# A change to a kernel

A Trainium2 kernel in Tile. Each change is traced through the code before it is run; then its result is given, and at the end why.

## The inputs

From the reference program:

~~~python
D_MODEL = 1024
BATCH = 1
SEQ = 1024
DEPTH = 2
CHUNK = 64
POOL_WINDOWS = (2, 4, 8, 16)
POOL_GROUPS = len(POOL_WINDOWS)
D_POOL = D_MODEL // 2
POOL_GW = D_POOL // POOL_GROUPS
D_CONV = D_MODEL // 2
CONV_WIDTH = 31
D_IN_EVEN = D_POOL + 2 * D_CONV
D_MIX_EVEN = D_POOL + D_CONV
SGU_LEN = 2 * CHUNK
SGU_HEADS = 4
D_SGU = D_MODEL
SGU_HD = D_SGU // SGU_HEADS
D_FF = 2816
FFN_CONV_WIDTH = 3
N_EVEN = (DEPTH + 1) // 2
N_ODD = DEPTH // 2
EPS = 1e-6
kernel_name = "pool_conformer_sgu_convffn_hybrid"
_first_inputs = setup_inputs
~~~

The reference program's inputs, by name, type and shape:

~~~text
x: float32 [1, 1024, 1024]
ev_w_in: float32 [1, 1024, 1536]
ev_pool_w: float32 [1, 4, 128, 128]
ev_pool_scale: float32 [1, 512]
ev_conv_w: float32 [1, 31, 512]
ev_conv_b: float32 [1, 512]
ev_cn_g: float32 [1, 512]
ev_cn_b: float32 [1, 512]
ev_w_out: float32 [1, 1024, 1024]
od_w_in: float32 [1, 1024, 2048]
od_vn_g: float32 [1, 1024]
od_vn_b: float32 [1, 1024]
od_w_s: float32 [1, 4, 128, 128]
od_b_s: float32 [1, 4, 128]
od_w_out: float32 [1, 1024, 1024]
ffn_w_up: float32 [2, 1024, 5632]
ffn_conv_w: float32 [2, 3, 5632]
ffn_conv_b: float32 [2, 5632]
ffn_w_down: float32 [2, 2816, 1024]
mix_norm_g: float32 [2, 1024]
ffn_norm_g: float32 [2, 1024]
final_norm_g: float32 [1024]
~~~

## The kernel

This version passes the check below. Parts that the changes do not touch are left out, as marked.

~~~python
from contextlib import ExitStack, contextmanager, nullcontext
import numpy as np
import concourse.bass as bass
import concourse.tile as tile
from concourse import mybir
from concourse._compat import with_exitstack
from concourse.masks import make_identity
F32 = mybir.dt.float32
F32R = mybir.dt.float32r
BF16 = mybir.dt.bfloat16
AF = mybir.ActivationFunctionType
ALU = mybir.AluOpType
PSUM = bass.MemoryType.PSUM
P = 128
D = 1024
S = 1024
HS = S // 2
KT = D // P
DP = 512
WINDOWS = (2, 4, 8, 16)
CW = 31
DFF = 2816
NF = DFF // P
NB = 2
PAD = 32
NSIDE = (9, 6, 8, 12)
LEAD = 6
LN0 = (36, 10, 4)
# ... lines 29 to 35 stand in the diff
for _name, _w in (
    ("mix_g", 2 * KT),
    ("ffn_g", 2 * KT),
    ("fin_g", KT),
    ("pool_scale", 4),
    ("conv_w", 4 * CW),
    ("conv_b", 4),
    ("cn_g", 4),
    ("cn_b", 4),
    ("vn_g", KT),
    ("vn_b", KT),
    ("fconv_w", 2 * 3 * 2 * NF),
    ("fconv_b", 2 * 2 * NF),
):
    COLS[_name] = _n
    _n += _w
NCOLS = _n
@with_exitstack
def trunk_kernel(ctx: ExitStack, tc: tile.TileContext, a: dict, out: bass.AP):
    nc = tc.nc
    xT, cols_d = a["xT"], a["cols"]
    const = ctx.enter_context(tc.tile_pool(name="const", bufs=1))
    xpool = ctx.enter_context(tc.tile_pool(name="xpool", bufs=1))
    actp = ctx.enter_context(tc.tile_pool(name="actp", bufs=28))
    npool = ctx.enter_context(tc.tile_pool(name="npool", bufs=2))
    tiny = ctx.enter_context(tc.tile_pool(name="tiny", bufs=2))
    now = {}
    @contextmanager
    def stage(name, psum):
        with (
            tc.tile_pool(name=name, bufs=1, reuse_waits="tile") as mp,
            tc.tile_pool(name=f"ps_{name}", bufs=psum, space=PSUM, reuse_waits="tile") as pp,
        ):
            now.update(mp=mp, pp=pp)
            yield mp
    def ps(name):
        return now["pp"].tile([P, HS], F32, tag="pp", name=name)
    def ps2(name):
        return [ps(f"{name}_{h}") for h in range(2)]
    def width(h):
        return HS if h < 2 else HS // 2
    def half(h):
        lo = h * HS if h < 2 else HS + (h - 2) * HS // 2
        return slice(lo, lo + width(h))
    pend = []
    def later(n, fn):
        pend.append([n, fn])
    def tick(n=1):
        for p in pend:
            p[0] -= n
        while True:
            due = [p for p in pend if p[0] <= 0]
            if not due:
                return
            pend.remove(due[0])
            due[0][1]()
    zero = const.tile([P, HS], BF16, name="zero")
    nc.vector.memset(zero, 0.0)
# ... lines 94 to 105 left out
    nc.scalar.activation(table, ones, AF.Sigmoid)
# ... lines 107 to 109 left out
    def col(name, i):
        c = COLS[name] + i
        return cols[:, c : c + 1]
    def split(src, H, L, leng=None):
        made = nc.scalar.copy(H, src)
        (leng or nc.gpsimd).tensor_tensor(L, src, H.bitcast(F32), op=ALU.subtract)
        return made
    def load_split(src_ap, shape, name, leng=None):
        mp = now["mp"]
        raw = mp.tile(shape, F32, tag="wr", name=f"r_{name}", bufs=2)
        nc.sync.dma_start(raw, src_ap)
        H = mp.tile(shape, F32R, tag="wh", name=f"H_{name}", bufs=4)
        L = mp.tile(shape, F32R, tag="wh", name=f"L_{name}", bufs=4)
        split(raw, H, L, leng)
        return H, L
    def wtile(w_d, name, leng=None):
        return load_split(w_d, [P, KT, P], name, leng=leng)
    def mm3(outs, wH, wL, xs, first, last):
        for o, (xH, xL) in zip(outs, xs):
            nc.tensor.matmul(o, wH, xH, start=first, stop=False)
            nc.tensor.matmul(o, wH, xL, start=False, stop=False)
        for o, (xH, xL) in zip(outs, xs):
            nc.tensor.matmul(o, wL, xH, start=False, stop=last)
        tick(sum(o.shape[-1] for o in outs) / HS)
    def gemm_half(o, W, act, h, ks=range(KT)):
        for k in ks:
            mm3([o], W[0][:, k], W[1][:, k], [act[k][h]], k == 0, k == KT - 1)
    def gemm(W, act, name):
        pt = ps2(f"p_{name}")
        for k in range(KT):
            mm3(pt, W[0][:, k], W[1][:, k], act[k], k == 0, k == KT - 1)
        return pt
    def gemm_pair(Ws, act, name):
        pts = [[None, None] for _ in range(2)]
        for h in range(2):
            for i in range(2):
                pts[i][h] = ps(f"p_{name}{i}_{h}")
                gemm_half(pts[i][h], Ws[i], act, h)
        return pts
    def token_sums(st, srcs):
        for tb in range(srcs[0].shape[-1] // P):
            for i, s in enumerate(srcs):
# ... lines 152 to 158 left out
    def rstd(st, n, scale, name):
        v = tiny.tile([P, n], F32, tag="v", name=f"v_{name}")
        nc.vector.tensor_scalar(v, st[:, :n], scale, EPS, op0=ALU.mult, op1=ALU.add)
        r = tiny.tile([P, n], F32, tag="r", name=f"r_{name}")
        nc.gpsimd.tensor_tensor(r, v, mhalf[:, :n], op=ALU.pow)
        return r
    def bcast(r, name):
        st = ps(f"bc_{name}")
        n = r.shape[-1]
# ... lines 168 to 176 left out
    x = [xpool.tile([P, S], F32, name=f"x{k}") for k in range(KT)]
    class Norm:
        def __init__(self, gname, goff, name, pool=npool, tags=("acc", "sq")):
            self.g, self.off, self.name, self.pool, self.tags = gname, goff, name, pool, tags
            self.acc = [{} for _ in range(4)]
        def feed(self, k, h, eng=nc.vector):
            n = f"{self.name}{k}{h}"
            acc = self.acc[h]
            sq = self.pool.tile([P, width(h)], F32, tag=self.tags[eng in acc], name=f"sq_{n}", bufs=2)
            nc.scalar.activation(sq, x[k][:, half(h)], AF.Square)
            if eng in acc:
                eng.tensor_tensor(acc[eng], acc[eng], sq, op=ALU.add)
            else:
                acc[eng] = sq
        def apply(self, h, fn, d0, d1):
            n = f"{self.name}{h}"
            def stats():
                st = ps(f"st_{n}")
                token_sums(st, list(self.acc[h].values()))
                r = rstd(st, width(h) // P, 1.0 / D, n)
                later(d1, lambda: fn(h, bcast(r, n)))
            later(d0, stats)
        def to(self, act):
            def fn(h, rb):
                for k in range(KT):
                    hf = npool.tile([P, HS], F32, tag="hf", name=f"hf_{self.name}{k}{h}", bufs=3)
                    nc.vector.scalar_tensor_tensor(
                        hf, x[k][:, half(h)], col(self.g, self.off + k), rb, op0=ALU.mult, op1=ALU.mult
                    )
                    H, L = act_half(act, k, h)
                    split(hf, H, L, nc.vector if k % 2 == 0 else nc.gpsimd)
            return fn
    def new_act(n):
        return [[None, None] for _ in range(n)]
    def act_half(act, k, h):
        t = actp.tile([P, 2, HS], F32R, tag="act", name=f"act{k}{h}")
        act[k][h] = [t[:, i] for i in range(2)]
        return act[k][h]
    def out_proj(w_d, act, nxt, fin, name, order=range(KT)):
        for h in range(2):
            for m in range(KT):
                W = wtile(w_d[m], f"{name}{m}_{h}")
                o = ps(f"po_{name}{h}{m}")
                for i, k in enumerate(order):
                    mm3([o], W[0][:, k], W[1][:, k], [act[k][h]], i == 0, i == KT - 1)
# ... lines 222 to 251 stand in the diff
                nc.gpsimd.tensor_tensor(s2, s1, a11, op=ALU.subtract)
            if p == 7:
                s3, s4 = self.sums
# ... lines 255 to 371 stand in the diff
                raws = []
                for part in range(2):
                    r = buf("raw", [P, KT, P], F32, f"r_u{layer}_{part}_{j}")
                    nc.sync.dma_start(r, a["w_up"][layer, part * NF + j])
                    raws.append(r)
# ... lines 377 to 508 stand in the diff
        for c in range(4):
            nc.gpsimd.memset(gl[c][:, :PAD], 0.0)
        y = [[None, None] for _ in range(4)]
        def conv(c, h, acc):
            def src(k):
                o = PAD + h * HS - (CW - 1 - k)
                return gl[c][:, o : o + HS]
            def w(k):
                return col("conv_w", c * CW + k)
            n = f"{c}{h}"
            nc.scalar.activation(acc, src(CW - 1), AF.Identity, bias=col("conv_b", c), scale=w(CW - 1))
            side = None
            for k in range(NSIDE[c]):
                pr = mp.tile([P, HS], F32, tag="pr" if k else "side", name=f"pr{n}_{k}", bufs=2)
                nc.scalar.activation(pr, src(k), AF.Copy, scale=w(k))
                if side is None:
                    side = pr
                else:
                    nc.gpsimd.tensor_tensor(side, side, pr, op=ALU.add)
            for k in range(CW - 2, NSIDE[c] - 1, -1):
                yield nc.vector.scalar_tensor_tensor(acc, src(k), w(k), acc, op0=ALU.mult, op1=ALU.add)
            if h == 0:
                y[c][0] = mp.tile([P, HS], F32, tag="y", name=f"y{c}0", bufs=4)
            else:
                y[c][1] = gl[c][:, PAD + HS :]
            nc.vector.tensor_tensor(y[c][h], acc, side, op=ALU.add)
        def convs(a_, b_, lead=0):
            runs = [conv(*i, ps("pc%d%d" % i)) for i in (a_, b_)]
            for step in range(lead):
                ins = next(runs[0])
            with tc.issue_after(ins.ins) if lead else nullcontext():
                while runs:
                    runs = [r for r in runs if next(r, None) is not None]
        n0 = [Norm("mix_g", 0, "n0"), Norm("mix_g", 0, "n0", mp, ("side", "pr"))]
        h0 = new_act(KT)
        rb = [mp.tile([P, HS], F32, tag="y", name=f"rb{h}", bufs=4) for h in range(2)]
        warm = ps("warm")
        for i in range(WARM):
            nc.tensor.matmul(warm[:, :P], ident, ident, start=True, stop=True)
        first = []
        for h in range(2):
            src = a["ev_in"][4 + 4 * h]
            raw = mp.tile([P, KT, P], F32, tag="wr", name=f"r_first{h}", bufs=2)
            W = [mp.tile([P, KT, P], F32R, tag="wh", name=f"{i}_first{h}", bufs=4) for i in "HL"]
            first.append(W)
            step = 4 if h else 2
            for lo in range(0, KT, step):
                ks = slice(lo, lo + step)
                nc.sync.dma_start(raw[:, ks], src[:, ks])
                last_split = split(raw[:, ks], W[0][:, ks], W[1][:, ks], nc.vector)
                if not h:
                    for k in range(lo, lo + step):
                        nc.sync.dma_start(x[k][:, half(0)], xT[k * P : (k + 1) * P, half(0)])
            if h:
                for k in range(KT):
                    nc.sync.dma_start(x[k][:, half(1)], xT[k * P : (k + 1) * P, half(1)])
        nc.scalar.dma_start(cols, cols_d)
        nc.sync.dma_start(pw, a["pool_w"].rearrange("g c d -> c g d"))
        for h in range(2):
            for k in range(KT):
                xk, g = x[k][:, half(h)], g0[:, k : k + 1]
                H, L = act_half(h0, k, h)
                made = nc.scalar.activation(H, xk, AF.Copy, scale=g)
                nc.vector.scalar_tensor_tensor(L, xk, g, H.bitcast(F32), op0=ALU.mult, op1=ALU.subtract)
        p0 = []
        def have_rb(h, p):
            nc.scalar.copy(rb[h], p)
            if h == 1:
                glu(0, *p0)
        for h in range(2):
            with tc.issue_after((made if h else last_split).ins):
                for k in range(KT):
                    n0[h].feed(k, h, nc.gpsimd if k % 2 and not h else nc.vector)
            n0[h].apply(h, have_rb, N0LAG[h], 3)
        def w_in(f):
            return wtile(a["ev_in"][f], f"win{f}")
        def glu(c, pv, pg):
            for h in range(2):
                g = gl[c][:, PAD + h * HS : PAD + (h + 1) * HS]
                nc.vector.tensor_tensor(g, pg[h], rb[h], op=ALU.mult)
                nc.scalar.activation(g, g, AF.Sigmoid)
                (nc.gpsimd if c else nc.vector).tensor_tensor(g, g, rb[h], op=ALU.mult)
                nc.vector.tensor_tensor(g, pv[h], g, op=ALU.mult)
# ... lines 592 to 595 left out
        def pool_group(g, delay):
            w = WINDOWS[g]
            n = HS + 16
            pz = gemm(w_in(g), h0, f"za{g}")
            pa = actp.tile([P, S], F32, tag="act", name=f"pa{g}")
            for h in range(2):
                u = npool.tile([P, n], F32, tag="hf", name=f"u{g}{h}", bufs=3)
                if h == 0:
                    nc.gpsimd.memset(u[:, :16], 0.0)
                else:
                    nc.vector.tensor_tensor(u[:, :16], pz[0][:, HS - 16 :], rb[0][:, HS - 16 :], op=ALU.mult)
                nc.vector.tensor_tensor(u[:, 16:], pz[h], rb[h], op=ALU.mult)
                s, width = u, 1
                while width < w:
                    t = npool.tile([P, n], F32, tag="acc", name=f"s{g}{h}_{width}")
                    lo = 16 - w + 2 * width
                    nc.gpsimd.tensor_tensor(t[:, lo:], s[:, lo:], s[:, lo - width : n - width], op=ALU.add)
                    s, width = t, 2 * width
                lo = 16
# ... lines 615 to 619 left out
            def mix():
# ... lines 621 to 623 left out
                H, L = [actp.tile([P, S], F32R, tag="act", name=f"ya{i}{g}") for i in "HL"]
# ... lines 625 to 631 left out
        def ln(h, d):
            acc = None
            def center():
# ... lines 635 to 638 left out
                for c in range(4):
# ... lines 640 to 643 left out
                    else:
                        sq = npool.tile([P, HS], F32, tag="sq", name=f"lsq{c}{h}", bufs=2)
# ... lines 646 to 653 left out
            def swish(r):
                rb = bcast(r, f"ln{h}")
                for c in range(4):
# ... lines 657 to 659 left out
                    sg = npool.tile([P, HS], F32, tag="hf", name=f"ysg{c}{h}", bufs=3)
                    nc.scalar.activation(sg, yt, AF.Sigmoid, bias=b)
                    nc.vector.scalar_tensor_tensor(yt, yt, b, sg, op0=ALU.add, op1=ALU.mult)
                    H, L = act_half(yb, c, h)
# ... lines 664 to 668 left out
        def wout(m, ks, name):
            src = a["ev_out"][m : m + 2, :, ks].rearrange("m p k c -> p m k c")
            return load_split(src, [P, 2, 4, P], name)
        def out_ya():
            for m in range(KT):
                if m % 2 == 0:
                    W = wout(m, slice(0, 4), f"evoa{m}")
# ... lines 676 to 680 left out
        def out_yb(h):
            for m in range(KT):
                if m % 2 == 0:
                    W = wout(m, slice(4, 8), f"evob{m}{h}")
# ... lines 685 to 711 left out
    with stage("mix1", 8) as mp:
        bias = mp.tile([P, KT, P], F32, name="bias")
        ws = mp.tile([P, 4, P], F32, name="ws")
        def spatial_weights():
            bs = mp.tile([P, 4, P], F32, tag="wr", name="bs", bufs=2)
# ... lines 717 to 722 left out
            pt = ps("rows")
# ... lines 724 to 726 left out
            for j in range(KT):
                q = slice(j // 2 * P, (j // 2 + 1) * P)
                nc.vector.scalar_tensor_tensor(
                    bias[:, j], pt[:, q], col("vn_b", j), bs[:, j // 2], op0=ALU.mult, op1=ALU.add
                )
        u = []
        def evict_u(j, pt):
            ut = actp.tile([P, S], F32, tag="act", name=f"ut{j}")
            for h in range(2):
                nc.scalar.activation(ut[:, half(h)], pt[h], AF.Gelu)
            u.append(ut)
        Ws = [wtile(a["od_u"][j], f"odu{j}") for j in range(2)]
        for j, pt in enumerate(gemm_pair(Ws, h2, "odu")):
            evict_u(j, pt)
        later(8, spatial_weights)
        for j in range(2, KT):
            evict_u(j, gemm(wtile(a["od_u"][j], f"odu{j}"), h2, f"odu{j}"))
        v = [[None, None] for _ in range(2)]
        def gate_in(h):
            for ch in range(2):
                pts = [ps(f"pv{h}{ch}_{i}") for i in range(4)]
                for k2 in range(4):
                    src = a["od_in"][k2 * 2 * P : (k2 + 1) * 2 * P, D + ch * HS : D + (ch + 1) * HS]
                    H, L = load_split(src.rearrange("(k p) c -> p k c", p=P), [P, 2, HS], f"wv{h}{ch}{k2}")
                    for kk in range(2):
                        k = 2 * k2 + kk
                        aH, aL = h2[k][h]
                        for n in range(4):
                            o = pts[n]
                            tn = slice(n * P, (n + 1) * P)
                            nc.tensor.matmul(o, aH[:, tn], H[:, kk], start=k == 0, stop=False)
                            nc.tensor.matmul(o, aH[:, tn], L[:, kk], start=False, stop=False)
                            nc.tensor.matmul(o, aL[:, tn], H[:, kk], start=False, stop=k == KT - 1)
                            tick()
                vt = mp.tile([P, 4, HS], F32, tag="v", name=f"v{h}{ch}", bufs=3)
# ... lines 762 to 764 left out
            st = tiny.tile([P, 4, 2, 6], F32, tag="bst", name=f"bst{h}", bufs=1)
            mv = tiny.tile([P, 4, 2], F32, tag="bmv", name=f"bmv{h}", bufs=1)
# ... lines 767 to 770 left out
            ve = tiny.tile([P, 4], F32, tag="v", name=f"ve{h}")
            nc.vector.tensor_scalar(ve, mv[:, :, 1], 1.0, EPS, op0=ALU.mult, op1=ALU.add)
            vr = tiny.tile([P, 4], F32, tag="r", name=f"vr{h}")
            nc.gpsimd.tensor_tensor(vr, ve, mhalf, op=ALU.pow)
            for ch in range(2):
                for n in range(4):
                    vt = v[h][ch][:, n]
                    nc.vector.tensor_scalar(
                        vt, vt, mv[:, n, 0:1], vr[:, n : n + 1], op0=ALU.subtract, op1=ALU.mult
                    )
        uv = new_act(KT)
        def spatial(h, j):
            pt = ps(f"psv{h}{j}")
# ... lines 784 to 787 left out
            nc.vector.scalar_tensor_tensor(
                sv, sv, col("vn_g", j), bias[:, j : j + 1].broadcast_to([P, 4, P]), op0=ALU.mult, op1=ALU.add
            )
            ut = u[j][:, half(h)]
            nc.vector.tensor_tensor(ut, pt, ut, op=ALU.mult)
            H, L = act_half(uv, j, h)
            split(ut, H, L, nc.vector if j % 2 == 0 else nc.gpsimd)
        gate_in(0)
        for j in range(KT):
            later(28 + 4 * j, lambda j=j: spatial(0, j))
        gate_in(1)
        tick(1000)
        for j in range(KT):
            later(28 + 4 * j, lambda j=j: spatial(1, j))
        n3 = Norm("ffn_g", KT, "n3")
        h3 = new_sets()
        out_proj(a["od_out"], uv, n3, first_sets(n3, h3), "odo")
    n4 = Norm("fin_g", 0, "n4")
    def final(h, rb):
        def store(k):
            xk = x[k][:, half(h)]
            nc.vector.scalar_tensor_tensor(xk, xk, col("fin_g", k), rb, op0=ALU.mult, op1=ALU.mult)
            nc.sync.dma_start(out[k * P : (k + 1) * P, half(h)], xk)
# ... lines 811 to 821 stand in the diff
    import concourse.bacc as bacc
    from concourse.bass_utils import run_bass_kernel_spmd
    i = {k: np.asarray(v) for k, v in inputs.items()}
    conv_w = i["ev_conv_w"][0].reshape(CW, 4, P).transpose(1, 0, 2)
    cols = [
        i["mix_norm_g"],
        i["ffn_norm_g"],
        i["final_norm_g"],
        i["ev_pool_scale"],
        conv_w,
        i["ev_conv_b"],
        i["ev_cn_g"],
        i["ev_cn_b"],
        i["od_vn_g"],
        i["od_vn_b"],
        i["ffn_conv_w"],
        i["ffn_conv_b"],
    ]
    arrays = {
        "xT": np.ascontiguousarray(i["x"][0].T),
        "cols": np.ascontiguousarray(np.concatenate([_columns(c) for c in cols], axis=1)),
        "ev_in": _tiles(i["ev_w_in"][0]),
        "pool_w": i["ev_pool_w"][0],
        "ev_out": _tiles(i["ev_w_out"][0]),
        "od_in": i["od_w_in"][0],
        "od_u": _tiles(i["od_w_in"][0][:, :D]),
        "wsT": np.ascontiguousarray(i["od_w_s"][0].transpose(2, 0, 1)),
# ... lines 849 to 855 stand in the diff
    aps = {
        k: nc.dram_tensor(f"in_{k}", v.shape, mybir.dt.from_np(v.dtype), kind="ExternalInput").ap()
        for k, v in arrays.items()
    }
    out = nc.dram_tensor("outT", (D, S), F32, kind="ExternalOutput").ap()
    with tile.TileContext(nc, schedule_with_timeline_sim=True) as tc:
        with tc.manual_schedule(engines={mybir.EngineType.PE}):
            trunk_kernel(tc, aps, out)
    r = run_bass_kernel_spmd(nc, [{f"in_{k}": v for k, v in arrays.items()}], core_ids=[0])
    return np.ascontiguousarray(r.results[0]["outT"].T)[None]
~~~

## The check

Each version is built for the chip and then run in the instruction-level simulator with its race detector on. The run must end, and the outputs must be finite and agree with the reference within bounds. A version can fail by a data race, a semaphore race, a deadlock, NaN or inf, wrong values, a read of memory that it has not written, or a refusal by the build. The simulator fills memory that was never written with NaN and refuses most reads of bytes that still belong to an earlier tile. Tile gives a tile its slot at its first write; tiles of one tag take their slots in the order in which the code first writes them, while other ready work may be reordered; a deadlock over slots is found when the kernel is built. The race detector takes semaphore waits and drains, with what follows from them, as order. Queue order serves between TensorE's matmuls and transposes, except in the row-tile case below; on another engine it does not order a compute instruction's write after an earlier compute instruction's read, whatever the distance. It also counts as data races, when nothing orders them, two engines on one PSUM bank and 32-partition quadrant, reads included; two matmuls from different row tiles of one tiling mode into one bank and quadrant; and two Pool instructions in which different Q7 cores both read or both write the same 16 partitions, the cores being counted from each operand's start partition. A wait on an engine's compute instruction covers its earlier compute instructions. Most reads of SBUF or PSUM bytes last written under another tensor's name are refused, padding included.

## Change 1, to the kernel above

~~~diff
--- before.py
+++ after.py
@@ -29,7 +29,7 @@
 LN1 = (8, 10, 5)
 WARM = 9
 N0LAG = (20, 33)
-NORM_LAG = ((8, 10), (6, 3), (7, 2), (0, 0))
+NORM_LAG = ((8, 10), (6, 5))
 EPS = 1e-6
 COLS = {}
 _n = 0
@@ -222,30 +222,41 @@
                 nc.vector.tensor_tensor(x[m][:, half(h)], o, x[m][:, half(h)], op=ALU.add)
                 nxt.feed(m, h)
             nxt.apply(h, fin, *NORM_LAG[h])
-    def new_set():
-        return actp.tile([P, 2, HS], F32R, tag="act", name="set")
     def put_set(sets, p, src, leng):
-        t = new_set()
+        t = actp.tile([P, 2, HS], F32R, tag="act", name="set")
         nc.scalar.copy(t[:, 0], src)
         leng.tensor_tensor(t[:, 1], src, t[:, 0].bitcast(F32), op=ALU.subtract)
         sets[p].append((t[:, 0], t[:, 1]))
-    BUFS = {"raw": 4, "S": 2, "hl": 6, "z": 3}
+    def new_sets():
+        return {p: [] for p in range(1, 8)}
+    UP_BUFS = {"raw": 4, "hl": 8, "z": 3}
+    DOWN_BUFS = {"raw": 10, "S": 4, "hl": 7}
     def buf(tag, shape, dtype, name):
-        if tag == "m":
-            return npool.tile(shape, dtype, tag="hf", name=name, bufs=3)
-        return now["mp"].tile(shape, dtype, tag=tag, name=name, bufs=BUFS[tag])
+        return now["mp"].tile(shape, dtype, tag=tag, name=name, bufs=now["bufs"][tag])
+    def hf_tile(name):
+        return npool.tile([P, HS], F32, tag="hf", name=name, bufs=3)
+    def matmul3(o, H, L, xH, xL, first, last):
+        nc.tensor.matmul(o, H, xH, start=first, stop=False, skip_group_check=True)
+        nc.tensor.matmul(o, H, xL, start=False, stop=False, skip_group_check=True)
+        nc.tensor.matmul(o, L, xH, start=False, stop=last, skip_group_check=True)
     class Quad:
-        def __init__(self, name, load, nk, sets, evict):
-            self.name, self.nk, self.sets, self.evict = name, nk, sets, evict
+        def __init__(self, name, load, sets, evict):
+            self.name, self.sets, self.evict = name, sets, evict
             self.load, self.a, self.sums = load, None, None
-        def operand(self, p):
+        def blocks(self):
             if self.a is None:
                 self.a = self.load()
-            a11, a12, a21, a22 = self.a
-            n = self.name
-            w = [P, self.nk, P]
+            return self.a
+        def parts(self, src, name):
+            t = buf("hl", [P, 2, 4 * P], F32R, f"w{name}_{self.name}")
+            H, L = [t[:, i].rearrange("p (k c) -> p k c", c=P) for i in range(2)]
+            nc.scalar.copy(H, src)
+            nc.gpsimd.tensor_tensor(L, src, H.bitcast(F32), op=ALU.subtract)
+            return H, L
+        def operand(self, p):
+            a11, a12, a21, a22 = self.blocks()
             if p == 5:
-                s = buf("S", [P, 2, self.nk * P], F32, f"S_{n}")
+                s = buf("hl", [P, 2, 4 * P], F32, f"S_{self.name}")
                 self.sums = [s[:, i].rearrange("p (k c) -> p k c", c=P) for i in range(2)]
                 s1, s2 = self.sums
                 nc.gpsimd.tensor_tensor(s1, a21, a22, op=ALU.add)
@@ -255,117 +266,118 @@
                 nc.gpsimd.tensor_tensor(s3, a11, a21, op=ALU.subtract)
                 nc.gpsimd.tensor_tensor(s4, a12, s4, op=ALU.subtract)
             src = {1: a11, 2: a12, 4: a22}[p] if p in (1, 2, 4) else self.sums[{5: 0, 6: 1, 7: 0, 3: 1}[p]]
-            t = buf("hl", [P, 2, self.nk * P], F32R, f"w{p}_{n}")
-            H, L = [t[:, i].rearrange("p (k c) -> p k c", c=P) for i in range(2)]
-            nc.scalar.copy(H, src)
-            nc.gpsimd.tensor_tensor(L, src, H.bitcast(F32), op=ALU.subtract)
-            return H, L
-        def product(self, p, o, start):
-            H, L = self.operand(p)
-            B = self.sets[p]
-            for k in range(self.nk):
-                xH, xL = B[k]
-                first = start and k == 0
-                nc.tensor.matmul(o, H[:, k], xH, start=first, stop=False, skip_group_check=True)
-                nc.tensor.matmul(o, H[:, k], xL, start=False, stop=False, skip_group_check=True)
-                nc.tensor.matmul(o, L[:, k], xH, start=False, stop=k == self.nk - 1, skip_group_check=True)
+            return self.parts(src, p)
+        def product(self, W, B, o, start):
+            for k in range(4):
+                matmul3(o, W[0][:, k], W[1][:, k], *B[k], start and k == 0, k == 3)
                 tick()
+        def bank(self, tag):
+            return now["pq"].tile([P, HS], F32, tag=tag, name=f"{tag}_{self.name}")
+        def copy_on(self, tag, src):
+            o = self.bank(tag)
+            if (tag, now["primed"].get(tag, 0)) in (("qb", 0), ("qb", 1), ("qe", 0), ("qe", 1)):
+                now["primed"][tag] = now["primed"].get(tag, 0) + 1
+                nc.tensor.matmul(o, zero[:, :P], zero, start=True, stop=True)
+            nc.scalar.copy(o, src)
+            return o
         def step(self, p):
-            n = self.name
+            W, B = self.operand(p), self.sets[p]
             if p == 1:
-                self.qa = now["pq"].tile([P, HS], F32, tag="qa", name=f"qa_{n}")
-                self.product(1, self.qa, True)
-                self.qb = now["pq"].tile([P, HS], F32, tag="qb", name=f"qb_{n}")
-                if now["primed"] < 2:
-                    now["primed"] += 1
-                    nc.tensor.matmul(self.qb, zero[:, :P], zero, start=True, stop=True)
-                nc.scalar.copy(self.qb, self.qa)
+                self.qa = self.bank("qa")
+                self.product(W, B, self.qa, True)
+                self.qb = self.copy_on("qb", self.qa)
             elif p == 5:
-                self.qe = now["pq"].tile([P, HS], F32, tag="qe", name=f"qe_{n}")
-                self.product(5, self.qe, True)
-                self.s5 = buf("m", [P, HS], F32, f"s5_{n}")
+                self.qe = self.bank("qe")
+                self.product(W, B, self.qe, True)
+                self.s5 = hf_tile(f"s5_{self.name}")
                 nc.scalar.copy(self.s5, self.qe)
-                self.evict(5, self)
             elif p == 6:
-                self.product(6, self.qb, False)
+                self.product(W, B, self.qb, False)
                 nc.vector.tensor_tensor(self.qe, self.qb, self.s5, op=ALU.add)
             elif p == 2:
-                self.product(2, self.qa, False)
-                self.evict(11, self)
+                self.product(W, B, self.qa, False)
+                self.evict(0, 0, self.qa)
             elif p == 7:
-                self.product(7, self.qb, False)
-                self.evict(22, self)
+                self.product(W, B, self.qb, False)
+                c22 = ps(f"c22_{self.name}")
+                nc.vector.tensor_tensor(c22, self.qb, self.s5, op=ALU.add)
+                self.evict(1, 1, c22)
             elif p == 3:
-                self.product(3, self.qe, False)
-                self.evict(12, self)
+                self.product(W, B, self.qe, False)
+                self.evict(0, 1, self.qe)
             else:
-                self.product(4, self.qb, False)
-                self.evict(21, self)
-    def run_quads(quads, half_first):
+                self.product(W, B, self.qb, False)
+                self.evict(1, 0, self.qb)
+        def early(self):
+            W = self.W = [None, None, None, None]
+            a = self.blocks()
+            o = [None, None]
+            self.on = [None, None]
+            for part in range(2):
+                W[2 * part] = self.parts(a[2 * part], f"e{2 * part}")
+                o[part] = self.bank("qa")
+                self.product(W[2 * part], self.sets[1], o[part], True)
+                self.on[part] = self.copy_on(("qb", "qe")[part], o[part])
+            for part in range(2):
+                W[2 * part + 1] = self.parts(a[2 * part + 1], f"e{2 * part + 1}")
+                self.product(W[2 * part + 1], self.sets[2], o[part], False)
+                self.evict(part, 0, o[part])
+        def late(self):
+            for part in range(2):
+                for i, p in enumerate((5, 3)):
+                    self.product(self.W[2 * part + i], self.sets[p], self.on[part], False)
+                self.evict(part, 1, self.on[part])
+    def run_quads(quads, n_early):
+        for q in quads[:n_early]:
+            q.early()
+        for q in quads[:n_early]:
+            q.late()
         n = len(quads)
-        order, i0 = [(0, 1), (0, 5)], 0
-        if half_first:
-            order = [(0, 1), (0, 2), (1, 1), (1, 2), (0, 5), (1, 5), (0, 6), (1, 6), (0, 7), (1, 7)]
-            order += [(0, 3), (1, 3), (0, 4), (2, 1), (1, 4), (2, 5)]
-            i0 = 2
-        for i in range(i0, n):
+        order = [(n_early, 1), (n_early, 5)]
+        for i in range(n_early, n):
             order += [(i, 6), (i, 2), (i + 1, 1), (i, 7), (i, 3), (i + 1, 5), (i, 4)]
         for i, p in order:
             if i < n:
-                yield i, p
                 quads[i].step(p)
     def first_sets(nxt, sets):
+        b0, b1 = [], []
+        n = nxt.name
+        def minus(eng, o, one, two):
+            eng.tensor_tensor(o, one, two, op=ALU.subtract)
+        def others(k):
+            last = k == 3
+            b12, b22 = b1[k][:, 0], b1[k][:, 1]
+            t1, b21 = b0[k][:, 0], b0[k][:, 1]
+            minus(nc.vector, t1, b22, t1)
+            put_set(sets, 6, t1, nc.vector)
+            t4 = hf_tile(f"t4_{n}") if last else b21
+            minus(nc.gpsimd, t4, b21, t1)
+            put_set(sets, 4, t4, nc.gpsimd)
+            t3 = hf_tile(f"t3_{n}") if last else b12
+            minus(nc.gpsimd, t3, b22, b12)
+            put_set(sets, 7, t3, nc.vector)
         def fn(h, rb):
             def norm(k, o):
                 nc.vector.scalar_tensor_tensor(
                     o, x[k][:, half(h)], col(nxt.g, nxt.off + k), rb, op0=ALU.mult, op1=ALU.mult
                 )
-            n = f"{nxt.name}"
-            if h == 0:
-                for p, lo in ((1, 0), (2, 4)):
-                    for k in range(lo, lo + 4):
-                        hf = npool.tile([P, HS], F32, tag="hf", name=f"hf_{n}{k}", bufs=3)
-                        norm(k, hf)
-                        put_set(sets, p, hf, nc.vector if k % 2 == 0 else nc.gpsimd)
-                return
             for k in range(4):
-                b, t, t34 = [buf("z", [P, 2, HS], F32, f"{i}_{n}{k}") for i in ("b", "t", "t34")]
-                norm(k, b[:, 0])
-                H, L = [i.bitcast(F32) for i in sets[1][k]]
-                nc.vector.tensor_tensor(t[:, 0], b[:, 0], H, op=ALU.subtract)
-                nc.vector.tensor_tensor(t[:, 0], t[:, 0], L, op=ALU.subtract)
-                put_set(sets, 5, t[:, 0], nc.gpsimd)
-                norm(k + 4, b[:, 1])
-                nc.vector.tensor_tensor(t[:, 1], b[:, 1], t[:, 0], op=ALU.subtract)
-                put_set(sets, 6, t[:, 1], nc.vector)
-                nc.vector.tensor_tensor(t34[:, 0], b[:, 1], b[:, 0], op=ALU.subtract)
-                put_set(sets, 7, t34[:, 0], nc.vector if k % 2 else nc.gpsimd)
-                put_set(sets, 3, b[:, 1], nc.gpsimd)
-                H, L = [i.bitcast(F32) for i in sets[2][k]]
-                nc.vector.tensor_tensor(t34[:, 1], H, t[:, 1], op=ALU.subtract)
-                nc.vector.tensor_tensor(t34[:, 1], t34[:, 1], L, op=ALU.add)
-                put_set(sets, 4, t34[:, 1], nc.vector)
+                b = actp.tile([P, 2, HS], F32, tag="act", name=f"b{h}_{n}{k}")
+                (b1 if h else b0).append(b)
+                for i in range(2):
+                    norm(k + 4 * i, b[:, i])
+                if h == 0:
+                    for i in range(2):
+                        put_set(sets, 1 + i, b[:, i], (nc.vector, nc.gpsimd)[i])
+                else:
+                    put_set(sets, 3, b[:, 1], nc.gpsimd)
+                    t1 = b0[k][:, 0]
+                    minus(nc.vector, t1, b[:, 0], t1)
+                    put_set(sets, 5, t1, nc.vector)
+                    later(14 + 6 * k, lambda k=k: others(k))
         return fn
-    def new_sets():
-        return {p: [] for p in range(1, 8)}
     NP = NF // 2
-    def turns(cap=3, window=4, build=9.0, mm=4.8):
-        done, made, free, t, last, todo = [0] * 4, [], [0.0] * NP, 0.0, 0.0, []
-        while min(done) < NP:
-            m = len([x for x in todo if x[0] == "turn"]) % 4
-            while len(made) < NP and len(made) < min(done) + window:
-                i = len(made)
-                last = max(last, free[i - window] if i >= window else 0.0) + build
-                made.append(last)
-                todo.append(("build", i))
-            lo = done[m]
-            hi = min(max(sum(a <= t for a in made), lo + 1), lo + cap, len(made))
-            t = max(t, made[hi - 1]) + mm * (hi - lo)
-            todo.append(("turn", m, lo, hi))
-            done[m] = hi
-            for i in range(min(done)):
-                free[i] = free[i] or t
-        return todo
+    EARLY = 2
     def up(layer, sets, hid_d):
         def load(j):
             def fn():
@@ -377,132 +389,168 @@
                 return raws[0][:, :4], raws[0][:, 4:], raws[1][:, :4], raws[1][:, 4:]
             return fn
         def evict(j):
-            z, edge = [None, None], [None]
-            def taps(part):
+            z, edge, done = [None, None], [None, None], []
+            def new_z(part):
+                if part == 1 and j == EARLY - 1:
+                    return [
+                        npool.tile([P, HS], F32, tag="sq", name=f"z{part}{h}_{layer}_{j}", bufs=2) for h in range(2)
+                    ]
+                t = buf("z", [P, 2, HS], F32, f"z{part}_{layer}_{j}")
+                return [t[:, h] for h in range(2)] + [t]
+            def fn(part, h, src):
                 f = part * NF + j
                 w = [col("fconv_w", (layer * 3 + i) * 2 * NF + f) for i in range(3)]
-                return w, col("fconv_b", layer * 2 * NF + f)
-            def main(part, h, src):
-                w, b = taps(part)
+                b = col("fconv_b", layer * 2 * NF + f)
                 if z[part] is None:
-                    z[part] = buf("z", [P, 2, HS], F32, f"z{part}_{layer}_{j}")
-                o = z[part][:, h]
+                    z[part] = new_z(part)
+                o = z[part][h]
                 nc.scalar.activation(o, src, AF.Identity, bias=b, scale=w[2])
                 for s in (1, 2):
                     nc.vector.scalar_tensor_tensor(
                         o[:, s:], src[:, : HS - s], w[2 - s], o[:, s:], op0=ALU.mult, op1=ALU.add
                     )
-            def border(part, last):
-                w, _ = taps(part)
-                o = z[part][:, 1]
-                for s in (1, 2):
-                    nc.vector.scalar_tensor_tensor(
-                        o[:, :s], last[:, 2 - s :], w[2 - s], o[:, :s], op0=ALU.mult, op1=ALU.add
-                    )
-            def fn(c, q):
-                if c == 11:
-                    main(0, 0, q.qa)
-                    edge[0] = tiny.tile([P, 2], F32, tag="edge", name=f"edge{layer}_{j}", bufs=3)
-                    nc.scalar.copy(edge[0], q.qa[:, HS - 2 :])
-                elif c == 22:
-                    nc.vector.tensor_tensor(q.s5, q.qb, q.s5, op=ALU.add)
-                    main(1, 1, q.s5)
-                elif c == 12:
-                    main(0, 1, q.qe)
-                    border(0, edge[0])
-                elif c == 21:
-                    main(1, 0, q.qb)
-                    border(1, q.qb[:, HS - 2 :])
+                done.append((part, h))
+                if h == 0:
+                    edge[part] = src[:, HS - 2 :]
+                    if (part, 1) not in done:
+                        e = tiny.tile([P, 2], F32, tag="edge", name=f"edge{part}{layer}_{j}", bufs=6)
+                        nc.scalar.copy(e, edge[part])
+                        edge[part] = e
+                if (part, 0) in done and (part, 1) in done:
+                    o, e = z[part][1], edge[part]
+                    for i, c, t in ((0, 1, 1), (0, 0, 0), (1, 1, 0)):
+                        oc = o[:, i : i + 1]
+                        nc.scalar.activation(oc, e[:, c : c + 1], AF.Identity, bias=oc, scale=w[t])
+                if len(done) == 4:
                     for h in range(2):
-                        sg = buf("m", [P, HS], F32, f"sg{layer}_{j}{h}")
-                        nc.scalar.activation(sg, z[1][:, h], AF.Sigmoid)
-                        nc.vector.tensor_tensor(z[1][:, h], z[1][:, h], sg, op=ALU.mult)
-                        nc.vector.tensor_tensor(z[0][:, h], z[0][:, h], z[1][:, h], op=ALU.mult)
-                    nc.sync.dma_start(hid_d[j], z[0])
+                        sg = ps(f"sg{layer}_{j}{h}")
+                        nc.scalar.activation(sg, z[1][h], AF.Sigmoid)
+                        nc.vector.tensor_tensor(sg, z[1][h], sg, op=ALU.mult)
+                        nc.vector.tensor_tensor(z[0][h], z[0][h], sg, op=ALU.mult)
+                    nc.sync.dma_start(hid_d[j], z[0][2])
             return fn
-        quads = [Quad(f"u{layer}_{j}", load(j), 4, sets, evict(j)) for j in range(NF)]
-        for _ in run_quads(quads, True):
-            pass
-    def down(layer, hid_d, nxt):
-        made = {}
-        def build(i):
-            z = []
-            for f in (2 * i, 2 * i + 1):
-                t = buf("z", [P, 2, HS], F32, f"d{layer}_{f}")
-                nc.sync.dma_start(t, hid_d[f])
-                z.append(t)
-            b11, b12, b21, b22 = z[0][:, 0], z[0][:, 1], z[1][:, 0], z[1][:, 1]
-            t12 = buf("z", [P, 2, HS], F32, f"t12d{layer}_{i}")
-            s = new_sets()
-            put_set(s, 1, b11, nc.vector)
-            nc.vector.tensor_tensor(t12[:, 0], b12, b11, op=ALU.subtract)
-            put_set(s, 5, t12[:, 0], nc.vector)
-            nc.vector.tensor_tensor(t12[:, 1], b22, t12[:, 0], op=ALU.subtract)
-            put_set(s, 6, t12[:, 1], nc.vector)
-            put_set(s, 2, b21, nc.vector)
-            nc.vector.tensor_tensor(b12, b22, b12, op=ALU.subtract)
-            put_set(s, 7, b12, nc.vector)
-            put_set(s, 3, b22, nc.vector)
-            nc.vector.tensor_tensor(b21, b21, t12[:, 1], op=ALU.subtract)
-            put_set(s, 4, b21, nc.vector)
-            made[i] = s
-        def load(m, lo, hi):
-            def fn():
-                raws = []
-                for mm in (2 * m, 2 * m + 1):
-                    r = buf("raw", [P, 2 * (hi - lo), P], F32, f"r_d{layer}_{mm}_{lo}")
-                    nc.sync.dma_start(r, a["w_down"][layer, mm, :, 2 * lo : 2 * hi])
-                    raws.append(r.rearrange("p (k two) c -> p two k c", two=2))
-                return raws[0][:, 0], raws[0][:, 1], raws[1][:, 0], raws[1][:, 1]
-            return fn
-        def evict(m, final):
-            def add(mm, h, src, eng=nc.vector):
-                xs = x[mm][:, half(h)]
-                eng.tensor_tensor(xs, src, xs, op=ALU.add)
-            def fn(c, q):
-                if c == 5:
-                    add(2 * m + 1, 1, q.s5, nc.gpsimd)
-                    return
-                mm, h, src = {
-                    11: (2 * m, 0, q.qa), 22: (2 * m + 1, 1, q.qb), 12: (2 * m, 1, q.qe), 21: (2 * m + 1, 0, q.qb)
-                }[c]
-                add(mm, h, src)
-                if final:
-                    nxt.feed(mm, h)
-            return fn
-        todo = turns()
-        quads = []
-        when = {}
-        for what in todo:
-            if what[0] == "build":
-                when.setdefault(len(quads), []).append(what[1])
+        run_quads([Quad(f"u{layer}_{j}", load(j), sets, evict(j)) for j in range(NF)], EARLY)
+    def down(layer, hid_d, nxt, fin):
+        A, B = [[None] * 4 for _ in range(2)]
+        hid, s2, s3 = {}, {}, {}
+        s3_d = [tc.dram_tile([P, HS], F32, name=f"s3_{layer}_{i}") for i in range(NP)]
+        def hidden(i):
+            if i not in hid:
+                b = []
+                for f in (2 * i, 2 * i + 1):
+                    t = actp.tile([P, 2, HS], F32, tag="act", name=f"hid{layer}_{f}")
+                    nc.sync.dma_start(t, hid_d[f])
+                    b += [t[:, 1], t[:, 0]]
+                hid[i] = b
+            return hid[i]
+        def raw(r, c, i):
+            t = buf("raw", [P, HS], F32, f"d{r}{c}_{layer}_{i}")
+            nc.sync.dma_start(t, a["w_down"][layer, r, c, i])
+            return t
+        def tt(eng, o, one, two, op=ALU.subtract):
+            eng.tensor_tensor(o, one, two, op=op)
+        def weights(p, i):
+            if p in (1, 2, 4):
+                src = raw(*{1: (0, 0), 2: (0, 1), 4: (1, 1)}[p], i)
+            elif p == 7:
+                src = buf("raw", [P, HS], F32, f"ds3_{layer}_{i}")
+                nc.sync.dma_start(src, s3_d[i])
             else:
-                _, m, lo, hi = what
-                class Sets:
-                    def __init__(self, lo, hi):
-                        self.lo, self.hi = lo, hi
-                    def __getitem__(self, p):
-                        return [made[i][p][0] for i in range(self.lo, self.hi)]
-                quads.append(
-                    Quad(f"d{layer}_{m}_{lo}", load(m, lo, hi), hi - lo, Sets(lo, hi), evict(m, hi == NP))
-                )
-        for i, p in run_quads(quads, False):
-            if p == 1:
-                for b in when.get(i, ()):
-                    build(b)
+                src = buf("S", [P, HS], F32, f"s{p}_{layer}_{i}")
+                if p == 5:
+                    tt(nc.gpsimd, src, raw(1, 0, i), raw(1, 1, i), ALU.add)
+                elif p == 6:
+                    a11, a21 = raw(0, 0, i), raw(1, 0, i)
+                    tt(nc.gpsimd, a11, a11, a21)
+                    nc.sync.dma_start(s3_d[i], a11)
+                    tt(nc.vector, src, raw(1, 1, i), a11)
+                    s2[i] = src
+                else:
+                    tt(nc.gpsimd, src, raw(0, 1, i), s2.pop(i))
+            t = buf("hl", [P, 2, HS], F32R, f"w{p}_{layer}_{i}")
+            nc.scalar.copy(t[:, 0], src)
+            tt(nc.gpsimd, t[:, 1], src, t[:, 0].bitcast(F32))
+            return t[:, 0], t[:, 1]
+        def operand(p, i):
+            b11, b12, b21, b22 = hidden(i)
+            if p == 5:
+                tt(nc.vector, b11, b12, b11)
+            elif p == 6:
+                tt(nc.vector, b11, b22, b11)
+            elif p == 7:
+                tt(nc.vector, b12, b22, b12)
+            elif p == 4:
+                tt(nc.vector, b21, b21, b11)
+            src = {1: b11, 5: b11, 6: b11, 3: b22, 7: b12, 2: b21, 4: b21}[p]
+            s = {p: []}
+            put_set(s, p, src, nc.vector)
+            return s[p][0]
+        def product(q, O, W, X, first, last):
+            c = slice(q * P, (q + 1) * P)
+            matmul3(O[q], W[0][:, c], W[1][:, c], *X, first, last)
+            tick()
+        def step(p, i):
+            O, first = {1: (A, True), 6: (A, False), 7: (A, False), 5: (B, True), 3: (B, False), 2: (B, True)}[p]
+            first = first and i == 0
+            W, X = weights(p, i), operand(p, i)
+            for q in range(4):
+                if first:
+                    O[q] = ps(f"p{p}_{layer}_{q}")
+                product(q, O, W, X, first, i == NP - 1)
+        def take(O, q, part, h, final=False):
+            m = 2 * q + part
+            xs = x[m][:, half(h)]
+            nc.vector.tensor_tensor(xs, O[q], xs, op=ALU.add)
+            if final:
+                nxt.feed(m, h)
+        def takes(O, part, h, final=False):
+            for q in range(4):
+                take(O, q, part, h, final)
+        def two(p, r, after_p, after_r):
+            for i in range(NP + 2):
+                if i < NP:
+                    step(p, i)
+                    if i == NP - 1:
+                        after_p()
+                if i >= 2:
+                    step(r, i - 2)
+            after_r()
+        def x12():
+            takes(A, 0, 0)
+        two(1, 5, lambda: takes(A, 0, 1), lambda: takes(B, 1, 0))
+        two(6, 3, x12, lambda: takes(B, 0, 0, True))
+        for i in range(NP):
+            step(7, i)
+        takes(A, 1, 0, True)
+        nxt.apply(0, fin, 10, 8)
+        for i in range(NP):
+            step(2, i)
+        takes(B, 0, 1, True)
+        tail = NP - 3
+        ops = []
+        for i in range(NP):
+            ops.append((weights(4, i), operand(4, i)))
+            if i < tail:
+                for q in range(4):
+                    product(q, A, *ops[i], False, False)
+        for q in range(4):
+            for i in range(tail, NP):
+                product(q, A, *ops[i], False, i == NP - 1)
+            take(A, q, 1, 1, True)
+        nxt.apply(1, fin, *NORM_LAG[1])
     def ffn(layer, sets, nxt, fin):
         hid_d = [tc.dram_tile([P, 2, HS], F32, name=f"hid{layer}_{j}") for j in range(NF)]
         with (
-            stage(f"ffn{layer}", 2) as fp,
             tc.tile_pool(name=f"pq{layer}", bufs=2, space=PSUM, reuse_waits="tile") as pq,
+            stage(f"up{layer}", 2),
         ):
-            now.update(pq=pq, primed=0)
-            tick(1000)
+            now.update(pq=pq, primed={}, bufs=UP_BUFS)
             up(layer, sets, hid_d)
-            down(layer, hid_d, nxt)
-            for h in range(2):
-                nxt.apply(h, fin, 0, 0)
-            tick(1000)
+        with stage(f"down{layer}", 8):
+            now.update(bufs=DOWN_BUFS)
+            down(layer, hid_d, nxt, fin)
+            while pend and layer == NB - 1:
+                tick()
     with stage("mix0", 8) as mp:
         pw = mp.tile([P, 4, P], F32, name="pw")
         gl = [mp.tile([P, PAD + S], F32, name=f"gl{c}") for c in range(4)]
@@ -811,11 +859,13 @@
         for k in range(KT):
             later(0, lambda k=k: store(k))
     ffn(1, h3, n4, final)
-    while pend:
-        tick(1)
 def _tiles(w):
     k, f = w.shape
     return np.ascontiguousarray(w.reshape(k // P, P, f // P, P).transpose(2, 1, 0, 3))
+def _blocks(w):
+    k, m = w.shape
+    t = w.reshape(k // P // 2, 2, P, m // P // 2, 2, P).transpose(4, 1, 0, 2, 3, 5)
+    return np.ascontiguousarray(t.reshape(2, 2, k // P // 2, P, m // 2))
 def _columns(v):
     return np.ascontiguousarray(v).reshape(-1, P).T
 def kernel(**inputs):
@@ -849,7 +899,7 @@
         "b_s": i["od_b_s"][0],
         "od_out": _tiles(i["od_w_out"][0]),
         "w_up": np.stack([_tiles(w) for w in i["ffn_w_up"]]),
-        "w_down": np.stack([_tiles(w) for w in i["ffn_w_down"]]),
+        "w_down": np.stack([_blocks(w) for w in i["ffn_w_down"]]),
     }
     arrays = {k: np.ascontiguousarray(v) for k, v in arrays.items()}
     nc = bacc.Bacc("TRN2", target_bir_lowering=False, num_devices=1, dynamic_dma_scratch_size=1024)
~~~

### Trace

1. Hunks in order.
- `NORM_LAG` shrinks to two pairs.
- The Quad code is rewritten: `UP_BUFS`, `DOWN_BUFS`, `S` folded into tag `hl`, and `copy_on` with a per-tag `primed` count.
- Two early quads (`early`/`late`) do plain products. `first_sets` keeps `b0`, `b1` in `actp`.
- `up` evicts with ACT border taps, PSUM `sg`, and one `z` pair in npool tag `sq`.
- `down` is new: lists `A` and `B` of four `pp` banks each, `hid` tiles in `act`, and `s3` through DRAM.
- `ffn` splits into stages `up` (pp 2 plus pq 6) and `down` (pp 8).
- The end loop moves into `ffn`. `_blocks` relays `w_down`.

2. `NORM_LAG[h]` in `out_proj` has h in 0, 1. Any use in lines 685 to 711 is left out. After `out_proj`, h=1 has 6+5=11 ticks pending. Quad 0's `early` ticks 4+4 for set 1, then 4 for set 2, so `fn(1)` runs at tick 11. Sets 5 and 3 are first read in `late`, after 32 ticks. `others(k)` come at 11+14+6k+..., where `later(14 + 6 * k` gives 25, 31, 37, 43. (The figures 25 to 43 already include the 11.) Set 6 is first read after 64 ticks. No list is indexed before it is filled.

3. Do the 28 `act` slots suffice for `first_sets`?
- `fn(0)`: `b0` 4 plus sets 1, 2 of 8 = 12. `fn(1)` adds 4+8, giving 24.
- `others(0)`: +3 = 27, then `b0[0]`, `b1[0]` go: 25. k=1: 28, then 26.
- k=2: sets 6 and 4 reach 28; `b0[2]` is then finished, and set 7 takes its place; `b1[2]` goes: 27.
- k=3: set 6 makes 28. `t4 = hf_tile` frees `b0[3]` before set 4, and `t3 = hf_tile` frees `b1[3]` before set 7.
The end is exactly 28 sets, so it fits.

4. Algebra of `up`. t1 = b12-b11, then b22-t1; t4 = b21-t1; t3 = b22-b12: the same four sets as the removed code. In `late`, `on[0]` = a11·b11, plus a11·(b12-b11), plus a12·b22, gives c12; part 1 is alike. Border taps: o[0] gets e[1]·w[1] and e[0]·w[0], and o[1] gets e[1]·w[0], which equals the old `border`.

5. Has-written bits: is each bank written by ACT primed? Quads 0 and 1 hold two `qb` and two `qe` at once, so all four banks get `nc.tensor.matmul(o, zero[:, :P], zero, start=True, stop=True)` before `nc.scalar.copy(o, src)`. The Trainium skill's PSUM page says ACT writes leave the bits alone, and a set bit means the next matmul adds. Later quads find the bits set by earlier matmuls.

6. `up` buffers. `hl`: 4 tiles per early quad, 8 in all, freed from `late` on. `z`: quad 0 takes two, quad 1 takes one plus two `sq` tiles, so 3 suffice. PSUM: 3 tags × 2 + 2 = 8 banks. `nc.vector.tensor_tensor(sg, z[1][h], sg, op=ALU.mult)` has one PSUM input, as does `c22`. SBUF for `up`: 15 × 4096 = 61440 bytes, the old sum exactly; `down` has 20480+8192+28672 = 57344.

7. Algebra of `down`. With `b += [t[:, 1], t[:, 0]]`, column 1 of the product is h=1 and column 2 is h=0. `_blocks` puts output parity first and k parity second, matching `a["w_down"][layer, r, c, i]`. M1 goes to (0,1); M5 to (1,0); A = M1+M6 to (0,0); B = M5+M3 to (0,0); A+M7 to (1,0); M2 to (0,1); A+M4 to (1,1). These are the right sums. Tag `S`: three `s2` tiles plus one `s3`-step tile make 4.

8. PSUM slots in `down`, phase by phase, pool `pp` with 8.
- `two(1, 5, ...)`: `step(1, 0)` allocates A[0..3]; `step(5, 0)` allocates B[0..3]. Live: 8. No norm is pending from `down` yet.
- `two(6, 3, ...)` and `step(7, i)` accumulate with first False, on the same 8.
- `takes(B, 0, 0, True)` is the last use of the old B: four banks become free.
- `takes(A, 1, 0, True)` reads A, but A stays live, since `product(q, A, *ops[i], False, ...)` still adds M4 to it.
- `nxt.apply(0, fin, 10, 8)` queues `stats` for 10 ticks later.
- `step(2, 0)`: the entry `2: (B, True)` sets `first`, so `O[q] = ps(...)` takes four new B tiles in the four free banks. Ticks 1 to 4. Live: A 4 + B 4 = 8.

9. Question: where does `stats` get its bank? Each `product` ticks once: i=0 gives ticks 1 to 4, i=1 gives 5 to 8, and i=2 gives tick 9 at q=0 and tick 10 at q=1. There `stats` runs `st = ps(f"st_{n}")`, a ninth `pp` tile, under the same tag, since `now["pp"]` is the pool of `stage(f"down{layer}", 8)`. A's release comes after p=4. B's release comes after `takes(B, 0, 1, True)`, which needs the matmuls of `step(2, i)` up to i=10.

10. Can the order give way? `tc.manual_schedule(engines={mybir.EngineType.PE})` keeps TensorE in code order. `token_sums(st, ...)` sums x² across partitions into PSUM. Its body is left out, but the Trainium skill's Vector page says that engine has no cross-partition reduction, GPSIMD cannot write PSUM, and ScalarE works lane by lane, so the writer is TensorE. Its matmuls stand after i=2, q=1 and before the other 34 products of step 2. They wait for a bank that only those later products can free. The wait closes on itself: `st` → release of B → `takes(B, 0, 1)` → `step(2, 10)` → PE order behind `st`. The other releaser, A, lies still later. No schedule of the other engines changes this.

11. Remaining places. At the second apply, B has been taken, so four banks are free for `st` and `bc`; the stage's closing loop flushes only layer 1. For layer 0, the h=1 normalisation arrives after 11 ticks of mix1, before `gemm_pair` reads h=1 at tick 16. These add no fault.

12. Weighing. Algebra, bits, SBUF and `act` counts hold. The ninth PSUM tile in `down` is met in layer 0 on every schedule and is a cycle over slots, found while building. The forecast is a deadlock.

Verdict before the run: it deadlocks (chance of passing: 4 in 100).

### Result

The version deadlocked.

~~~text
DeadlockException: Deadlock detected!
Tile w2_0_9_7439 (needed by I-7440, InstTensorCopy from kernel.py::471) is waiting for a slot of tag 'hl' of pool 'down0' (bufs=7); all of that tag's slots are held by w2_0_2_7245, w2_0_3_7274, w2_0_4_7294, w2_0_5_7359, w2_0_6_7379, w2_0_7_7399, w2_0_8_7419.
Tile st_n20_7257 (needed by I-7258, InstMatmult from kernel.py::152) is waiting for a slot of tag 'pp' of pool 'ps_down0' (bufs=8); all of that tag's slots are held by p1_0_0_5829, p1_0_1_5833, p1_0_2_5837, p1_0_3_5841, p2_0_0_7207, p2_0_1_7211, p2_0_2_7215, p2_0_3_7219.
Tile d11_0_8_7660 (needed by I-7661, InstDMACopy from kernel.py::448) is waiting for a slot of tag 'raw' of pool 'down0' (bufs=10); all of that tag's slots are held by d01_0_10_7457, d01_0_9_7437, d11_0_0_7492, d11_0_1_7513, d11_0_2_7534, d11_0_3_7555, d11_0_4_7576, d11_0_5_7597, d11_0_6_7618, d11_0_7_7639.
If the tiles on a line above must be live at the same time, raise bufs= for their tag or give some of them another tag.
  line 911, in kernel: with tile.TileContext(nc, schedule_with_timeline_sim=True) as tc:
~~~

## Trying a fix

Steps 9 and 10 found this fault: `st_n20_7257` waits for a ninth slot of tag 'pp' in `ps_down0` (bufs=8), held by `p1_0_0` to `p1_0_3` and `p2_0_0` to `p2_0_3`. The 'hl' and 'raw' lines follow from stalled TensorE. The norm must start after B is taken.

~~~diff
--- before.py
+++ after.py
@@ -523,8 +523,8 @@
             step(7, i)
         takes(A, 1, 0, True)
-        nxt.apply(0, fin, 10, 8)
         for i in range(NP):
             step(2, i)
         takes(B, 0, 1, True)
+        nxt.apply(0, fin, 10, 8)
         tail = NP - 3
         ops = []
~~~

B's four banks no longer depend on TensorE work behind `st`; A, `st` and the broadcast need at most six of eight. The broadcast falls at tick 18 of 44, after five operands of product 4 release ten `hid` tiles. The 12 left plus likely eight for the next activations make 20 of 28, where the old place had 22 plus eight. Both norms' accumulators fit two slots. The remaining risk is a hidden fault past the deadlock. Chance of passing: 85 in 100.

The patched version passed the check.

The run confirms that the wait is gone, and the check found no other fault in the patched version; it was not run on a chip. The patch cures the cycle and gives up the overlap of this norm with M2's products. "The norm must start after B is taken" is too strong as far as the bank of `st` goes: with a first delay of 0 in the old place, `stats` would run at the first tick of step 2, when only `A` and one new tile are live, and the Vector engine's read in `rstd` would release `st` without later TensorE work. The broadcast would still need a place with free `act` slots, and no run tried this. The "20 of 28", partly a guess, omits product 4's own `act` sets; no run tested that count.

## Why change 1 failed

The deciding rule is that a tile first written by TensorE cannot wait for a slot that only later TensorE work releases. It comes from `manual_schedule(engines={mybir.EngineType.PE})` and `bufs=8`. Before the change, the quads accumulated in a separate pool, `pq`, and `nxt.apply(h, fin, 0, 0)` stood after `run_quads` had been used up, so no accumulator was open when `stats` asked for its bank.

On a chip. The build stops while the instructions are being ordered, so no program exists and nothing reaches a chip.

The trace in hindsight. Steps 8 to 10 decided it, and their counts hold.

Step 2 is false in "Set 6 is first read after 64 ticks". The order starts with `(n_early, 1), (n_early, 5)`, eight more ticks, so it is 72; the check it served still closes.

Step 10 inferred the writer of `st` from a left-out body; the message's `InstMatmult` settles that. Step 2 left the uses of `NORM_LAG` in omitted lines open; the patched version keeps the two pairs and passes. Step 11's view that a norm after `B` is taken finds free banks agrees with the repair. Its count of four is too low: at the second apply `A` has been taken as well, so all eight are free or about to be, and in layer 0 the callbacks fire in the pool of `mix1`. Its conclusion stands.

Step 12 says that the `act` counts hold, but step 3 counted `first_sets` and not `down`. At the call's old place, 22 `hid` tiles and likely eight tiles of the next activations would have met 28 slots. The trace named no such fault, and no run showed it.

To carry over. When a delayed callback allocates from the same PSUM tag as open accumulators, count its ticks to the exact product where it fires and add the banks live there. If no slot is free there and its matmul precedes, in fixed TensorE order, the products that must finish before any bank is released, the slots form a cycle.
